# A change to a kernel

A Trainium2 kernel in raw Bass. Each change is traced through the code before it is run; then its result is given, and at the end why.

## The inputs

From the reference program:

~~~python
D_MODEL = 1024
BATCH = 1
SEQ = 256
DEPTH = 1
BRANCH_W = D_MODEL // 2
POOL_WINDOWS = (2, 4, 8, 16)
N_POOL_GROUPS = len(POOL_WINDOWS)
POOL_GROUP_W = BRANCH_W // N_POOL_GROUPS
DILATED_GROUPS = ((128, 1), (512, 4), (2048, 16))
N_ATT_GROUPS = len(DILATED_GROUPS)
HEAD_DIM = 64
HEADS_PER_GROUP = BRANCH_W // HEAD_DIM
N_ATT_HEADS = N_ATT_GROUPS * HEADS_PER_GROUP
QKV_W = N_ATT_HEADS * HEAD_DIM
Q_BLOCK = 128
NUM_BUCKETS = 32
MAX_DISTANCE = 1024
IN_W = 2 * BRANCH_W + 3 * QKV_W + BRANCH_W + 2 * D_MODEL
RMS_EPS = 1e-6
NEG_INF = -1e30
DEPTH_2 = 2
N_MIXERS = 2
N_CONV_LAYERS = (DEPTH_2 + N_MIXERS - 1) // N_MIXERS
N_ATTN_LAYERS = DEPTH_2 // N_MIXERS
CONV_WIDTH = 3
N_HEADS = 16
N_KV_HEADS = 4
HEAD_DIM_2 = D_MODEL // N_HEADS
GROUP = N_HEADS // N_KV_HEADS
WINDOW = 128
BLOCK = 128
NEG_INF_2 = -1e30
N_BUCKETS = 32
MAX_DISTANCE_2 = 128
PEER_HEADS = 8
N_KEYS = 128
N_EXPERTS = N_KEYS * N_KEYS
PEER_TOPK = 16
QUERY_DIM = 256
SUB_DIM = QUERY_DIM // 2
def setup_inputs(seed=0):
    out = dict(first_inputs(seed))
    for name, value in second_inputs(seed + 1).items():
        if name != "x":
            out[name + "_2"] = value
    return out
def setup_inputs(seed=0):
    import zlib
    import numpy as np
    out = dict(_drawn_inputs(seed))
    spreads = {}
    factors = {'b_gate': 8.0,
     'attn_norm_g_2': 8.0,
     'attn_sink_2': 8.0,
     'rel_bias_2': 8.0,
     'ffn_norm_g_2': 8.0,
     'peer_w_q_2': 3.716,
     'peer_subkeys_2': 3.732,
     'peer_u_2': 4.127,
     'peer_v_2': 3.7,
     'final_norm_g_2': 2.873}
    for name, (base, spread) in spreads.items():
        noise = np.random.default_rng([zlib.crc32(name.encode()), seed]).standard_normal(out[name].shape)
        drawn = base * np.exp(spread * noise) if base else spread * noise
        out[name] = __import__('jax').numpy.asarray(drawn.astype(out[name].dtype))
    for name, factor in factors.items():
        out[name] = (out[name] * factor).astype(out[name].dtype)
    return out
~~~

## The kernel

This version passes the check below. Parts that the changes do not touch are left out, as marked.

~~~python
from contextlib import ExitStack
import numpy as np
import concourse.bass as bass
from concourse import mybir
F32 = mybir.dt.float32
U32 = mybir.dt.uint32
ALU = mybir.AluOpType
ACT = mybir.ActivationFunctionType
AX_X = mybir.AxisListType.X
P = 128
SEQ = 256
D = 1024
TILES = SEQ // P
KC = D // P
EPS = 1e-6
MASKED = -1e30
ONE = 1
LOWEST = -3e38
UP = 2.0 ** 26
GUESS = float(0x5f3759df + 2 ** 30)
NEWTON = (3.0, 12.0, 768.0)
BRANCH = 512
A_IN, A_GATE, Q1, K1, V1, B_GATE, G_LOG = 0, 512, 1024, 2560, 4096, 5632, 6144
GROUPS = ((128, 1), (512, 4), (2048, 16))
NG = len(GROUPS)
HEADS1 = 8
HD = 64
POOL_GROUPS = 4
REL = 512
CLASSES = 4
CLASS = SEQ // CLASSES
ROWS1 = REL + 2 * 2 * CLASS
REACH = SEQ + 2
ATT1 = SEQ + 2 * CLASS
PAIRS1 = HEADS1 // 2
HEADS2 = 16
WINDOW2 = 128
# ... lines 38 to 41 left out
UNITS = PEER_HEADS * TILES
# ... lines 43 to 45 left out
RING_ORDERS = ((0, 1, 7, 2, 3, 4, 5, 6, 8), tuple(range(RING)))
# ... lines 47 to 49 left out
PF_NORM, PF_CONV, PF_ATT, PF_POOL, PF_BG, PF_CW = 0, 8, 16, 24, 28, 44
PF_FFN = 68
PF_ALL = 84
C_ID, C_INV, C_IOTA = 0, 128, 1152
# ... lines 54 to 85 left out
def arrival(unit, e):
    turn = RING_ORDERS[0].index(place(unit, e))
# ... lines 88 to 93 left out
def step(norm, tile):
    return NORMS.index((norm, tile)) + 1
def buckets(rel, far):
    n = np.abs(rel)
# ... lines 98 to 112 stand in the diff
    pos = np.arange(SEQ)
    for g in range(POOL_GROUPS):
        half = 1 << g
        count = np.minimum(pos + half - 1, SEQ - 1) - np.maximum(pos - half, 0) + 1
# ... lines 117 to 119 left out
def build(nc, A, out):
    with ExitStack() as ctx:
        def sb(name, shape, dt=F32):
# ... lines 123 to 130 stand in the diff
        x = sb("x", [P, TILES, D])
        xn = sb("xn", [P, TILES, D])
        hT = sb("hT", [P, KC, SEQ])
# ... lines 134 to 140 stand in the diff
        root = sb("root", [P, TILES])
        rinv = sb("rinv", [P, TILES])
        small = sb("small", [P, 64])
        arena = sb("arena", [P, 32128])
# ... lines 145 to 148 left out
        def at(first, *shape):
            n = int(np.prod(shape))
            v = arena[:, first:first + n]
            if len(shape) == 2:
                v = v.rearrange("p (a b) -> p a b", a=shape[0])
            elif len(shape) == 3:
                v = v.rearrange("p (a b c) -> p a b c", a=shape[0], b=shape[1])
            return v
        bias1 = at(0, TILES, HEADS1, ATT1)
        hT4 = at(6144, KC, TILES, 3 * CLASS)
        q1 = at(9216, NG, SEQ)
        k1 = at(9984, NG, SEQ)
        v1 = at(10752, TILES, NG * P)
# ... lines 162 to 170 stand in the diff
        row_diag = at(25616, TILES, P)
        ones = at(25872, P)
        root_row = at(26000, SEQ)
# ... lines 174 to 227 left out
        bias2 = (at(8208, HEADS2, BIAS2), at(14352, HEADS2, BIAS2))
# ... lines 229 to 233 left out
        prob2 = at(27904, 3, 2, BIAS2)
        x_loaded = [sem(f"x_loaded{t}") for t in range(TILES)]
        const_loaded = sem("const_loaded")
# ... lines 237 to 253 stand in the diff
        w4_landed = sem("w4_landed")
        wo2_landed = sem("wo2_landed")
        gain_loaded = sem("gain_loaded")
# ... lines 257 to 259 left out
        chunk_done = [sem(f"chunk_done{b}") for b in range(3)]
# ... lines 261 to 265 left out
        xn_done = sem("xn_done")
        half_turned = sem("half_turned")
        tile_turned = sem("tile_turned")
        tile_turned_act = sem("tile_turned_act")
        tile_turned_dve = sem("tile_turned_dve")
        dve_step = sem("dve_step")
        act_step = sem("act_step")
        q1_copied = sem("q1_copied")
        k1_copied = sem("k1_copied")
# ... lines 275 to 339 left out
        def by_class(v):
            return v.rearrange("p g (a r) -> p g r a", r=CLASSES)
# ... lines 342 to 345 left out
        def by_group(b):
            return flat(b)[:, 0:KC * HEAD_W].rearrange("p (g k c) -> p g k c", g=NG, k=KC)
# ... lines 348 to 373 left out
        def late_columns(i):
            return (psB[:, 0:512], psC[:, 512:1024], psB[:, 512:1024])[i].rearrange("p (m t) -> p m t", m=4)
        def tile_columns(n, t):
            return TURNED_TO[n][t][:].rearrange("p (c t) -> p c t", c=KC)
# ... lines 378 to 398 stand in the diff
                    load_heads(i, b)
            def load(b, use, src):
                if (b, use - 1) in FREED_BY:
                    reader, count = FREED_BY[b, use - 1]
                    sp.wait_ge({"queries": queries_done, "q2": q2_done, "kv2": kv2_done}[reader], count)
                else:
                    sp.wait_ge(chunk_done[b], ONE + done_value(b, use - 1))
                sp.dma_start(wbuf[:, b], src).then_inc(w_landed[b], 16)
# ... lines 407 to 422 left out
            load(0, 8, cols("conv_w_in", 0))
            load(1, 8, cols("conv_w_in", D))
            sp.wait_ge(xn_done, step(1, 1))
# ... lines 426 to 432 stand in the diff
            load(*QUERY_FILLS[0][1], cols("peer_w_q0", 512))
            for c in (2, 3):
                load(*QUERY_FILLS[0][c], cols("peer_w_q0", c * 512))
            load(*Q_FILLS[0], cols("attn_w_qkv", 0))
            load(*KV_FILL, cols("attn_w_qkv", D))
            load(*Q_FILLS[1], cols("attn_w_qkv", 512))
            sp.wait_ge(landed[place(UNITS - 1, TOPK - 1)], arrival(UNITS - 1, TOPK - 1))
            sp.wait_ge(bias2_loaded[0], 16)
# ... lines 441 to 447 stand in the diff
            sp.wait_ge(keys_done, NPARTS)
            sp.dma_start(subk, A["subk"][1].rearrange("p (c n) -> p c n", c=16)).then_inc(subk_loaded, 16)
            load(*QUERY_FILLS[1][0], cols("peer_w_q1", 0))
# ... lines 451 to 457 left out
            sp.wait_ge(xn_done, step(6, 0))
# ... lines 459 to 461 left out
            sp.wait_ge(xn_done, step(6, 1))
            sp.dma_start(out[P:2 * P, 512:D], xn[:, 1, 512:D]).then_inc(out_stored, 16)
            sp.wait_ge(out_stored, 48)
        @block.gpsimd
        def _(pool):
# ... lines 467 to 489 stand in the diff
            pool.dma_start(wpool, A["w_pool"][0].rearrange("g c d -> c g d")).then_inc(wpool_loaded, 16)
            pool.wait_ge(pooled_done, 1)
            nc.gpsimd.memset(cu[:], 0.0).then_inc(pads_zero, 1)
            def gathers(layer):
                if layer:
                    pool.wait_ge(x_added, 7)
                for unit in range(UNITS * layer, UNITS * (layer + 1)):
                    pool.wait_ge(expert_ready, unit + layer + (1 if unit == UNITS * layer else 2))
                    for g in range(UNIT_GROUPS):
                        if unit == UNITS * layer and g == UNIT_GROUPS // 2:
                            pool.wait_ge(expert_ready, unit + layer + 2)
                        for e in range(g * GROUP, (g + 1) * GROUP):
# ... lines 502 to 505 left out
                            if unit == UNITS and e == RING - 2:
                                pool.wait_ge(max2_done, 2 * HEADS2)
                            pool.wait_ge(ring_free, unit * TOPK + e + 1)
                            pool.sem_inc(pool_waited, 1)
                            to, i = ring[:, place(unit, e)], apart_at(unit, e)
# ... lines 511 to 518 left out
                            pool.indirect_dma_start(to[:, 0:D], None, halves, bass.IndirectOffsetOnAxis(ap=half_row[:, 0, i:i + 1], axis=0))\
                                .then_inc(half_landed[i], 16)
                            pool.indirect_dma_start(to[:, D:2 * D], None, halves, bass.IndirectOffsetOnAxis(ap=half_row[:, 1, i:i + 1], axis=0))\
                                .then_inc(landed[place(unit, e)], 16)
# ... lines 523 to 529 stand in the diff
            def norm(k, t):
                nc.scalar.activation(xn[:, t], x[:, t], ACT.Square, accum_out=sumsq[:, t:t + 1]).then_inc(sumsq_done, 1)
            def norm_in_halves(layer):
                act.wait_ge(x_half, layer + 1)
                nc.scalar.activation(xn[:, 1, 0:512], x[:, 1, 0:512], ACT.Square, accum_out=small[:, 56:57]).then_inc(sumsq_half, 1)
                if layer == 0:
                    act.wait_ge(half_turned, 1)
                    for c in range(4):
                        last = nc.scalar.activation(hT[:, c, P:SEQ], tile_columns(3, 1)[:, c], ACT.Copy,
                                                    scale=pf[:, PF_ATT + c:PF_ATT + c + 1])
                    last.then_inc(tile_turned_act, 1)
# ... lines 541 to 565 stand in the diff
                    act.wait_ge(sc1_done, 4 * i)
# ... lines 567 to 576 stand in the diff
                        act.wait_ge(probT1_done, 4 * (i - 1) + u + 1)
                    nc.scalar.activation(prob1[:, u], bank1(u)[:, 0:ATT1], ACT.Exp, bias=small[:, u:u + 1], scale=-1.0,
                                         accum_out=small[:, 4 + u:5 + u]).then_inc(exp1_done, 1)
                act.wait_ge(chunk_done[2], ONE + i + 1)
# ... lines 581 to 587 left out
                nc.scalar.activation(v1[upper, :, 2 * P:3 * P], halves[upper, :, P:2 * P], ACT.Copy).then_inc(v1_copied, 1)
            for n, (b, src, dst) in enumerate(((1, psB, sig_a), (2, psC, sig_b))):
                act.wait_ge(chunk_done[b], ONE + 5)
                nc.scalar.activation(dst, src[:], ACT.Sigmoid).then_inc(sig_done, 1)
            for j in range(2):
                act.wait_ge(merged_done, j) if j else act.wait_ge(gates_done, 2)
                for n, (b, src, dst) in ((1, (1, psB, sig_b)), (0, (0, psA, sig_a))):
                    act.wait_ge(chunk_done[b], ONE + 6 + j)
# ... lines 596 to 600 left out
            for t in range(TILES):
                act.wait_ge(x_added, t + 1)
                norm(1, t)
                act.wait_ge(xn_done, step(1, t))
                norm(2, t)
                turned_out(1, t, PF_CONV)
            act.wait_ge(chunk_done[1], ONE + 9)
            nc.scalar.activation(gate_c, psB[:].rearrange("p (m t) -> p m t", m=4), ACT.Copy).then_inc(gc_copied, 1)
            act.wait_ge(near_done, 1)
            act.wait_ge(conv_done, 1)
            nc.scalar.activation(gate_c[:, :, 0:NEAR], near_columns(psD, NEAR), ACT.Copy).then_inc(gc_copied, 1)
            def softmax_exp(unit):
                act.wait_ge(topk_done, unit + (ONE + 1))
                scale = 1.0 if unit % UNITS else rinv[:, 0:1]
                nc.scalar.activation(gate_e, sel_v, ACT.Exp, bias=small[:, 8:9], scale=scale,
                                     accum_out=small[:, 9:10]).then_inc(gate_exp, 1)
            def first_queries_out(layer):
                q = NPARTS * layer
                products, turned, _ = first_views(layer)
# ... lines 620 to 622 left out
                nc.scalar.activation(turned[:, 0], products[0], ACT.Copy).then_inc(first_queries_copied, 1)
                act.wait_ge(queries_done, q + 1)
                nc.scalar.activation(turned[:, 1], products[1], ACT.Copy).then_inc(pq_copied, 1)
            def first_scores_out(layer):
                _, _, keyed = first_views(layer)
                act.wait_ge(first_lists_read, layer + 1)
                nc.scalar.activation(scores[:, 0, 0:2], keyed, ACT.Copy).then_inc(scores_ready, 1)
            def queries_out(layer, part):
                q = NPARTS * layer + part
                products, turned, _, _ = part_views(layer, part)
# ... lines 633 to 635 left out
                nc.scalar.activation(turned, products, ACT.Copy).then_inc(pq_copied, 1)
            def scores_out(layer, part):
                q = NPARTS * layer + part
                _, _, keyed, kept = part_views(layer, part)
                act.wait_ge(keys_done, q + 1)
                if part < PEER_HEADS:
                    act.wait_ge(xn_done, step(3 + 2 * layer, 0))
                    nc.scalar.activation(kept, keyed, ACT.Copy, scale=rinv[:, 0:1]).then_inc(scores_ready, 1)
                else:
                    nc.scalar.activation(kept, keyed, ACT.Copy).then_inc(scores_ready, 1)
            def keys_out(t):
                to = slice(t * P, (t + 1) * P)
                act.wait_ge(kv2_done, 2 * t + 1)
                nc.scalar.activation(kT2[:, :, to], psA[:, 0:2 * P].rearrange("p (c t) -> p c t", c=2), ACT.Copy).then_inc(k2_copied, 1)
# ... lines 650 to 726 left out
            nc.scalar.activation(gate_c1, late_columns(0), ACT.Copy).then_inc(gc_copied, 1)
            softmax_exp(0)
            peer(0)
            def attend(t):
                def copy_probs(n):
# ... lines 732 to 734 left out
                    nc.scalar.activation(probT2[:, n % 2], psD[:, 0:512], ACT.Copy).then_inc(probT2_copied, 1)
# ... lines 736 to 751 left out
            def last_heads_out():
                for n in range(8 * TILES - LAST_HEADS, 8 * TILES):
                    act.wait_ge(av2_done, n + 1)
                    nc.scalar.activation(hT[:, n % 8, P:2 * P], psD[:, 512:512 + P][:, ::-1], ACT.Copy).then_inc(att2_copied, 1)
# ... lines 756 to 768 left out
        def _(pe):
            mm = nc.tensor.matmul
            def turn(n, t, src, first=0):
                for c in range(first, KC):
                    last = nc.tensor.transpose(tile_columns(n, t)[:, c], src[:, t, c * P:(c + 1) * P], ident)
                last.then_inc(tile_turned, 1)
            def turn_first_half():
                for c in range(KC // 2):
                    last = nc.tensor.transpose(tile_columns(3, 1)[:, c], x[:, 1, c * P:(c + 1) * P], ident)
                last.then_inc(half_turned, 1)
            def turned_in(n, t):
                pe.wait_ge(tile_turned_act, 2 * n + t + 1)
                pe.wait_ge(tile_turned_dve, 2 * n + t + 1)
            def tile_product(dst, b, m, t):
                for k in range(KC):
                    last = mm(dst[:, m * SEQ + t * P:m * SEQ + (t + 1) * P], wbuf[:, b, k, m * P:(m + 1) * P],
                              hT[:, k, t * P:(t + 1) * P], start=(k == 0), stop=(k == KC - 1))
                return last
            def mixer(n, t, j, src, halves=None, first=0, count=KC):
# ... lines 788 to 796 left out
                if t == 1:
                    last.then_inc(chunk_done[b], 1)
                elif j == 1:
                    last.then_inc(mixer_out, 1)
            def columns(dst, b, use, src=hT, k0=0, k1=KC, count=True):
                pe.wait_ge(w_landed[b], landed_value(b, use))
                for m in range(4):
                    for k in range(k0, k1):
                        last = mm(dst[:, m * SEQ:(m + 1) * SEQ], wbuf[:, b, k, m * P:(m + 1) * P], src[:, k - k0],
                                  start=(k == k0), stop=(k == k1 - 1))
# ... lines 807 to 839 stand in the diff
                pe.wait_ge(hT4_done, 1)
                for t in range(TILES):
                    for first, cols_of in ((0, slice(0, 2 * P)), (CLASS, slice(2 * P, 3 * P))):
# ... lines 843 to 845 left out
                last.then_inc(chunk_done[2], 1)
            def scores_of(i, t):
# ... lines 848 to 850 left out
                for a in range(2):
                    rows = slice(HD * a, HD * a + HD)
                    mm(bank1(2 * t + a)[:, 0:SEQ], q1[rows, 0, t * P:(t + 1) * P], k1[rows, 0], start=True, stop=True)
                for r in range(2):
                    for j in range(2):
                        g, own = 1 + (j ^ r), slice((2 * t + r) * CLASS, (2 * t + r + 1) * CLASS)
                        for a in range(2):
                            rows = slice(HD * a, HD * a + HD)
# ... lines 859 to 881 left out
            def attended(i, turned):
# ... lines 883 to 885 left out
                times_v(i, 0)
                turn_probs(i, 2, turned)
# ... lines 888 to 917 stand in the diff
                scores_of(i, 1)
                project_values(i)
# ... lines 920 to 960 left out
            pe.wait_ge(xn_done, step(2, 0))
# ... lines 962 to 966 left out
            pe.wait_ge(xn_done, step(2, 1))
# ... lines 968 to 970 left out
            conv_columns(0, psA, 1, range(4)).then_inc(chunk_done[0], 1)
            conv_columns(1, psB, 1, range(4)).then_inc(chunk_done[1], 1)
# ... lines 973 to 1006 left out
            def queries(layer, part, m):
                q = NPARTS * layer + part
                products, _, _, _ = part_views(layer, part)
# ... lines 1010 to 1016 left out
            def keys(layer, part):
                q = NPARTS * layer + part
                _, turned, keyed, _ = part_views(layer, part)
# ... lines 1020 to 1065 left out
            def attend(t):
                def scores_of(n):
# ... lines 1068 to 1070 left out
                    for a in range(2):
                        rows = slice(a * HD, (a + 1) * HD)
# ... lines 1073 to 1228 left out
        def _(dve):
# ... lines 1230 to 1242 left out
            def root_of(k, t, halves=None):
                m, y, z = meansq[:, t:t + 1], root[:, t:t + 1], rinv[:, t:t + 1]
                if halves is None:
                    dve.wait_ge(sumsq_done, step(k, t))
                    link(nc.vector.tensor_scalar(m, sumsq[:, t:t + 1], -UP / D, -UP * EPS, ALU.mult, ALU.add))
                else:
                    dve.wait_ge(sumsq_half, halves + 1)
                    link(nc.vector.tensor_scalar(small[:, 57:58], small[:, 56:57], -UP / D, -UP * EPS, ALU.mult, ALU.add))
                    dve.wait_ge(sumsq_done, step(k, t))
# ... lines 1252 to 1255 left out
                for n, three in enumerate(NEWTON):
                    to = z if n == len(NEWTON) - 1 else y
                    link(nc.vector.scalar_tensor_tensor(out=z, in0=y, scalar=m, in1=y, op0=ALU.mult, op1=ALU.mult))
                    link(nc.vector.scalar_tensor_tensor(out=to, in0=z, scalar=three, in1=y, op0=ALU.add, op1=ALU.mult))
            def scaled(t, gains, dst, halves=None):
                z = rinv[:, t:t + 1]
                if dst is None:
                    nc.vector.tensor_scalar(row_diag[:, t], ident, z, None, ALU.mult).then_inc(xn_done, 1)
# ... lines 1264 to 1267 left out
                elif gains is not None:
                    dve.wait_ge(gain_loaded, 16 * gains)
# ... lines 1270 to 1276 left out
                        last.then_inc(xn_half, 1)
                last.then_inc(xn_done, 1)
            def norm(k, t, gains, dst, halves=None):
# ... lines 1280 to 1296 stand in the diff
                    dve.wait_ge(mixer_out, n + 1)
                elif n < 2:
                    for b, use in MIXER_FILLS[n]:
                        dve.wait_ge(chunk_done[b], ONE + use + 1)
                else:
                    dve.wait_ge(chunk_done[OUT_FILL[0]], ONE + done_value(*OUT_FILL))
                    dve.wait_ge(out2_done, 1)
# ... lines 1304 to 1332 stand in the diff
                nc.vector.tensor_copy(bias1[:, t, :, 0:SEQ].rearrange("p h (r a) -> p h r a", r=CLASSES), back)
            dve.wait_ge(hank4_loaded, 64)
            for t in range(TILES):
                last = nc.vector.tensor_copy(bias1[:, t, :, SEQ:ATT1].rearrange("p h (j a) -> p h j a", j=2), hank4[:, :, :, ::-1])
            link(last)
            def row_max(i, u):
                t, a = u // 2, u % 2
                dve.wait_ge(sc1_done, 4 * i + 2 * t + 2)
                nc.vector.tensor_tensor_reduce(out=bank1(u)[:, 0:ATT1], in0=bank1(u)[:, 0:ATT1], in1=bias1[:, t, 2 * i + a],
                                               scale=-1.0, scalar=-LOWEST, op0=ALU.add, op1=ALU.min,
# ... lines 1343 to 1364 left out
            for i in range(PAIRS1):
                if i:
                    attended(i - 1, psA)
# ... lines 1368 to 1373 stand in the diff
            def window(dst, src, g, lo, hi, shift):
                left = 1 if shift == 0 else shift
                link(nc.vector.tensor_tensor(dst[:, g:4, PAD + lo:PAD + hi], src[:, g:4, PAD + lo - left:PAD + hi - left],
# ... lines 1377 to 1387 left out
            nc.vector.tensor_tensor(gate_a, psB[:], sig_a, ALU.mult).then_inc(gates_done, 1)
            dve.wait_ge(sig_done, 2)
            nc.vector.tensor_tensor(gate_b, psC[:], sig_b, ALU.mult).then_inc(gates_done, 1)
            dve.wait_ge(gates_done, 2)
            dve.wait_ge(att1_turned, 1)
            nc.vector.tensor_tensor(ybT.rearrange("p m (a q) -> p m a q", q=CLASSES),
                                    psD[:].rearrange("p (m q a) -> p m a q", m=4, q=CLASSES),
                                    gate_b.rearrange("p (m a q) -> p m a q", m=4, q=CLASSES), ALU.mult).then_inc(yb_done, 1)
# ... lines 1396 to 1401 left out
            for j in range(2):
                dve.wait_ge(merge_sig, 2 * j + 2)
                dve.wait_ge(chunk_done[2], ONE + 6 + j)
# ... lines 1405 to 1409 left out
            for t in range(TILES):
                residual(0, t)
                norm(1, t, 1, x)
                dve.wait_ge(xn_done, step(1, t))
# ... lines 1414 to 1427 left out
            dve.wait_ge(chunk_done[2], ONE + 8)
            link(nc.vector.tensor_tensor(cu[:, :, 1:1 + SEQ], psC[:].rearrange("p (m t) -> p m t", m=4), gate_c, ALU.mult))
            taps(0, cu, cacc, SEQ)
            dve.wait_ge(chunk_done[0], ONE + 9)
            nc.vector.tensor_tensor(cT[:, 0:4], psA[:].rearrange("p (m t) -> p m t", m=4), cacc[:], ALU.mult).then_inc(conv_done, 1)
# ... lines 1433 to 1438 left out
            nc.vector.tensor_tensor(cT[:, 4:8, 0:P], near_columns(psB, P), cacc[:, :, 0:P], ALU.mult).then_inc(conv_done, 1)
# ... lines 1440 to 1447 left out
            def peer(layer, attend=None):
# ... lines 1449 to 1457 left out
                def first_lists():
                    _, _, keyed = first_views(layer)
# ... lines 1460 to 1469 left out
                def chosen(r, src, wide, shift):
                    half = slice(8 * r, 8 * r + 8)
# ... lines 1472 to 1633 left out
                nc.vector.tensor_tensor(x[:, 1, 0:512], psB[:, 0:512], x[:, 1, 0:512], ALU.add).then_inc(x_half, 1)
                dve.wait_ge(ring_free, RING + TOPK * (base + UNITS))
                nc.vector.tensor_tensor(x[:, 1, 512:D], psB[:, 512:D], x[:, 1, 512:D], ALU.add).then_inc(x_added, 1)
                if layer:
                    norm(6, 1, 4, xn, halves=1)
            def queries2_out(t, c, src):
                dve.wait_ge(q2_done, 2 * t + c + 1)
                rows = src[:, c * 512:(c + 1) * 512].rearrange("p (j t) -> p j t", j=4)
                to = qT[:, 4 * c:4 * c + 4, t * P:(t + 1) * P]
                if t == 0:
                    nc.vector.tensor_scalar(to, rows[:, :, ::-1], HD ** -0.5, None, ALU.mult).then_inc(q2_copied, 1)
# ... lines 1645 to 1648 left out
            def attend(t):
# ... lines 1650 to 1667 left out
                def heads_out(n):
                    dve.wait_ge(av2_done, n + 1)
                    nc.vector.tensor_copy(hT[:, n % 8, t * P:(t + 1) * P], psD[:, 512:512 + P][:, ::-1]).then_inc(att2_copied, 1)
                dve.wait_ge(bias2_loaded[t], 16)
# ... lines 1672 to 1683 left out
            nc.vector.tensor_scalar(row_diag2, ident, rinv[:, 1:2], None, ALU.mult).then_inc(xn_done, 1)
# ... lines 1685 to 1693 left out
            dve.wait_ge(roots_spread, 2)
# ... lines 1695 to 1700 left out
def kernel(**inputs):
    import concourse.bacc as bacc
    from concourse.bass_utils import run_bass_kernel_spmd
    def raw(name):
# ... lines 1705 to 1711 stand in the diff
    by_pairs = qkv[:, :D].reshape(D, 2, 2, 4, HD).transpose(0, 1, 3, 2, 4).reshape(D, D)
    w_qkv = np.concatenate([by_pairs, qkv[:, D:]], axis=1)
    w_o = wo.reshape(2, 2, 4, HD, D).transpose(0, 2, 1, 3, 4).reshape(D, D)
# ... lines 1715 to 1723 left out
    for i in range(PAIRS1):
        for first in (Q1, K1, V1):
            by_groups = np.stack([w_in[:, :, first + g * 512 + i * P:first + g * 512 + (i + 1) * P] for g in range(NG)], axis=1)
            heads.append((by_groups if first != V1 else by_groups.transpose(0, 2, 1, 3)).reshape(P, KC * HEAD_W))
    arrays["heads"] = np.stack(heads).reshape(PAIRS1, 3, P, KC * HEAD_W)
    arrays["subk"] = np.ascontiguousarray(raw("peer_subkeys_2").transpose(0, 4, 1, 2, 3).reshape(2, P, 16 * NKEYS))
# ... lines 1730 to 1736 stand in the diff
    out = nc.dram_tensor("out", (SEQ, D), F32, kind="ExternalOutput").ap()
    build(nc, aps, out)
    r = run_bass_kernel_spmd(nc, [{f"in_{n}": a for n, a in arrays.items()}], core_ids=[0])
    return r.results[0]["out"].reshape(1, SEQ, D)
~~~

## The check

Each version is built for the chip and then run in the instruction-level simulator with its race detector on. The run must end, and the outputs must be finite and agree with the reference within bounds. A version can fail by a data race, a semaphore race, a deadlock, NaN or inf, wrong values, a read of memory that it has not written, or a refusal by the build. The simulator fills memory that was never written with NaN and refuses most reads of bytes that still belong to an earlier tile.

## Change 1, to the kernel above

~~~diff
--- before.py
+++ after.py
@@ -98,15 +98,17 @@
     nf = np.maximum(n, 1).astype(np.float32)
     large = 8 + (np.log(nf / np.float32(8)) / np.float32(np.log(far / 8)) * np.float32(8)).astype(np.int32)
     return np.where(rel > 0, 16, 0) + np.where(n < 8, n, np.minimum(large, 15))
-def bucket_table():
+def bias_classes():
     rel = (SEQ - 1) - np.arange(REL)
     inside = np.abs(rel) < SEQ
     rows = []
     for n, (window, dil) in enumerate(GROUPS):
         apart = CLASSES * ((CLASS - 1) - np.arange(2 * CLASS)) if n else rel
         rows.append(np.where((np.abs(apart) < SEQ) & (apart % dil == 0) & (np.abs(apart) <= window // 2), buckets(apart, 1024), 32))
-    rows.append(np.where(inside & (np.abs(rel) <= WINDOW2), buckets(-rel, 128), 32))
-    return (np.arange(33)[:, None] == np.concatenate(rows)[None, :]).astype(np.float32)
+    return rows, np.where(inside & (np.abs(rel) <= WINDOW2), buckets(-rel, 128), 32)
+def bias_rows(table, classes):
+    padded = np.concatenate([table, np.full((1, table.shape[1]), MASKED, np.float32)], axis=0)
+    return padded[classes].T
 def constants():
     c = np.zeros((P, C_ALL), np.float32)
     c[:, C_ID:C_ID + P] = np.eye(P)
@@ -123,8 +125,6 @@
             return ctx.enter_context(nc.sbuf_tensor(name, shape, dt))
         def sem(name):
             return ctx.enter_context(nc.semaphore(name))
-        bias_rows1 = nc.dram_tensor("bias_rows1", [HEADS1, ROWS1], F32)
-        bias_rows2 = nc.dram_tensor("bias_rows2", [HEADS2, REL], F32)
         ps = [ctx.enter_context(nc.psum_tensor(f"ps{i}", [P, 1024], F32)) for i in range(4)]
         psA, psB, psC, psD = ps
         wbuf = sb("wbuf", [P, 3, KC, 512])
@@ -134,7 +134,6 @@
         gain_row = sb("gain_row", [P, D])
         pf = sb("pf", [P, PF_ALL])
         const = sb("const", [P, C_ALL])
-        rb = sb("rb", [P, 24 + HEADS2])
         sinks = sb("sinks", [P, HEADS2])
         sumsq = sb("sumsq", [P, TILES])
         meansq = sb("meansq", [P, TILES])
@@ -162,9 +161,6 @@
         prob1 = at(11520, 4, ATT1)
         probT1 = at(13056, 4, 3, P)
         att1 = at(15360, TILES, BRANCH)
-        bucket = at(16384, ROWS1 + REL)
-        row1 = at(18432, ROWS1)
-        row2 = at(19968, REL)
         hank0 = at(20480, HEADS1, REACH)
         hank4 = at(22544, HEADS1, 2, CLASS)
         raw = at(23568, KC, SEQ)
@@ -237,17 +233,15 @@
         ident_loaded = sem("ident_loaded")
         param_loaded = sem("param_loaded")
         sinks_loaded = sem("sinks_loaded")
-        rb_cleared = sem("rb_cleared")
-        rb_loaded = sem("rb_loaded")
         pads_zero = sem("pads_zero")
-        rows_done = sem("rows_done")
-        rows_copied = sem("rows_copied")
-        rows_stored = sem("rows_stored")
+        xT_loaded = [sem(f"xT_loaded{h}") for h in range(2)]
         hank0_loaded = sem("hank0_loaded")
         hank4_loaded = sem("hank4_loaded")
         hT4_done = sem("hT4_done")
         ones_ready = sem("ones_ready")
         roots_spread = sem("roots_spread")
+        raw_act = sem("raw_act")
+        raw_dve = sem("raw_dve")
         hT_scaled = sem("hT_scaled")
         first_landed = [sem(f"first_landed{g}") for g in range(NG)]
         bias2_loaded = [sem(f"bias2_loaded{t}") for t in range(TILES)]
@@ -378,21 +372,27 @@
         block = ctx.enter_context(nc.Block())
         @block.sync
         def _(sp):
-            sp.dma_start(x[:, 0], A["x"][0, 0:P]).then_inc(x_loaded[0], 16)
-            sp.dma_start(const[:, C_ID:C_ID + P], A["const"][:, C_ID:C_ID + P]).then_inc(ident_loaded, 16)
-            sp.dma_start(x[:, 1], A["x"][0, P:2 * P]).then_inc(x_loaded[1], 16)
-            sp.dma_start(pf[:], A["pf"]).then_inc(param_loaded, 16)
             def load_heads(i, b):
                 sp.wait_ge(chunk_done[b], ONE + i)
                 sp.dma_start(flat(b)[:, 0:KC * HEAD_W], A["heads"][i, b]).then_inc(w_landed[b], 16)
-            sp.wait_ge(chunk_done[0], ONE)
-            for g in range(NG):
+            def load_columns(h):
+                half = slice(h * KC // 2, (h + 1) * KC // 2)
+                sp.dma_start(hT[:, half], A["xT"][:, half]).then_inc(xT_loaded[h], 16)
+            def load_first(g):
                 sp.dma_start(flat(0)[:, g * KC * P:(g + 1) * KC * P], A["heads"][0, 0, :, g * KC * P:(g + 1) * KC * P])\
                     .then_inc(first_landed[g], 16)
+            sp.dma_start(pf[:], A["pf"]).then_inc(param_loaded, 16)
+            load_columns(0)
+            load_first(0)
+            load_columns(1)
+            load_first(1)
+            for t in range(TILES):
+                sp.dma_start(x[:, t], A["x"][0, t * P:(t + 1) * P]).then_inc(x_loaded[t], 16)
+            load_first(2)
+            sp.dma_start(const[:, C_ID:C_ID + P], A["const"][:, C_ID:C_ID + P]).then_inc(ident_loaded, 16)
             load_heads(0, 1)
-            sp.dma_start(bucket[0:33], A["bucket"]).then_inc(const_loaded, 16)
+            load_heads(0, 2)
             sp.dma_start(const[:, C_INV:C_ALL], A["const"][:, C_INV:C_ALL]).then_inc(const_loaded, 16)
-            load_heads(0, 2)
             sp.dma_start(gain_row[:], A["final_gain"].partition_broadcast(P)).then_inc(gain_loaded, 16)
             for i in range(1, PAIRS1):
                 for b in range(3):
@@ -426,7 +426,7 @@
             sp.dma_start(subk, A["subk"][0].rearrange("p (c n) -> p c n", c=16)).then_inc(subk_loaded, 16)
             sp.dma_start(gain_row[:], A["ffn_norm_g_2"][0].partition_broadcast(P)).then_inc(gain_loaded, 16)
             sp.dma_start(w4, cols("peer_w_q0", 0)).then_inc(w4_landed, 16)
-            sp.wait_ge(tile_turned, 4)
+            sp.wait_ge(tile_turned, 2)
             sp.dma_start(spare2, last_late[:, 6:8]).then_inc(late_landed[2], 16)
             load(1, 9, cols("conv_w_out", 0))
             load(2, 8, cols("conv_w_out", 512))
@@ -441,7 +441,7 @@
             for c in range(2):
                 sp.wait_ge(ring_free, RING + UNITS * TOPK - (2, 0)[c])
                 sp.dma_start(wo2[c], cols("attn_w_o", c * 512)).then_inc(wo2_landed, 16)
-            sp.dma_start(bias2[1][:, :, 0:SEQ], bass.AP(bias_rows2, 0, [[1, P], [REL, HEADS2], [1, SEQ]])).then_inc(bias2_loaded[1], 16)
+            sp.dma_start(bias2[1][:, :, 0:SEQ], bass.AP(A["bias_rows2"].tensor, 0, [[1, P], [REL, HEADS2], [1, SEQ]])).then_inc(bias2_loaded[1], 16)
             sp.wait_ge(xn_done, step(3, 1))
             sp.dma_start(gain_row[:], A["ffn_norm_g_2"][1].partition_broadcast(P)).then_inc(gain_loaded, 16)
             sp.dma_start(last_gain, A["final_norm_g_2"].partition_broadcast(P)).then_inc(last_gain_loaded, 16)
@@ -467,23 +467,16 @@
             for s in counts_from_one:
                 pool.sem_inc(s, ONE)
             pool.sem_inc(ring_free, RING)
-            nc.gpsimd.memset(rb[:], MASKED).then_inc(rb_cleared, 1)
-            pool.wait_ge(rb_cleared, 1)
-            pool.dma_start(rb[0:32, 0:24], A["rel_bias"]).then_inc(rb_loaded, 16)
-            pool.dma_start(rb[0:32, 24:40], A["rel_bias_2"]).then_inc(rb_loaded, 16)
+            pool.wait_ge(ident_loaded, 16)
             pool.dma_start(sinks[:], A["attn_sink_2"][0].partition_broadcast(P)).then_inc(sinks_loaded, 16)
-            pool.wait_ge(rows_copied, 2)
-            pool.dma_start(bias_rows1.ap(), row1[0:HEADS1, :]).then_inc(rows_stored, 16)
-            pool.dma_start(bias_rows2.ap(), row2[0:HEADS2]).then_inc(rows_stored, 16)
-            pool.wait_ge(rows_stored, 32)
             for r in range(2):
                 half = slice(r * CLASS, (r + 1) * CLASS)
-                pool.dma_start(hank0[half], bass.AP(bias_rows1, r, [[CLASSES, CLASS], [ROWS1, HEADS1], [1, REACH]]))\
+                pool.dma_start(hank0[half], bass.AP(A["bias_rows1"].tensor, r, [[CLASSES, CLASS], [ROWS1, HEADS1], [1, REACH]]))\
                     .then_inc(hank0_loaded, 16)
             for r in range(2):
                 half = slice(r * CLASS, (r + 1) * CLASS)
                 for j in range(2):
-                    pool.dma_start(hank4[half, :, j], bass.AP(bias_rows1, REL + 2 * CLASS * (j ^ r),
+                    pool.dma_start(hank4[half, :, j], bass.AP(A["bias_rows1"].tensor, REL + 2 * CLASS * (j ^ r),
                                                               [[1, CLASS], [ROWS1, HEADS1], [1, CLASS]])).then_inc(hank4_loaded, 16)
             nc.gpsimd.memset(uT[:], 0.0).then_inc(pads_zero, 1)
             pool.wait_ge(att1_done, 16)
@@ -523,7 +516,7 @@
             gathers(0)
             pool.wait_ge(ring_free, RING + UNITS * TOPK - 5)
             pool.wait_ge(landed[place(UNITS - 1, TOPK - 2)], arrival(UNITS - 1, TOPK - 2))
-            pool.dma_start(bias2[0][:, :, 0:SEQ], bass.AP(bias_rows2, P, [[1, P], [REL, HEADS2], [1, SEQ]])).then_inc(bias2_loaded[0], 16)
+            pool.dma_start(bias2[0][:, :, 0:SEQ], bass.AP(A["bias_rows2"].tensor, P, [[1, P], [REL, HEADS2], [1, SEQ]])).then_inc(bias2_loaded[0], 16)
             gathers(1)
         @block.scalar
         def _(act):
@@ -541,25 +534,24 @@
                 act.wait_ge(x_added, (6, 10)[layer])
                 nc.scalar.activation(xn[:, 1, 512:D], x[:, 1, 512:D], ACT.Square, accum_out=sumsq[:, 1:2]).then_inc(sumsq_done, 1)
             def turned_out(n, t, gain):
-                act.wait_ge(tile_turned, 2 * n + t + 1)
+                act.wait_ge(tile_turned, 2 * n + t - 1)
                 src, to = tile_columns(n, t), slice(t * P, (t + 1) * P)
-                into = hT if n else raw
                 if gain is None:
-                    last = nc.scalar.activation(into[:, 0:4, to], src[:, 0:4], ACT.Copy)
+                    last = nc.scalar.activation(hT[:, 0:4, to], src[:, 0:4], ACT.Copy)
                 else:
                     for c in range(4):
-                        last = nc.scalar.activation(into[:, c, to], src[:, c], ACT.Copy, scale=pf[:, gain + c:gain + c + 1])
+                        last = nc.scalar.activation(hT[:, c, to], src[:, c], ACT.Copy, scale=pf[:, gain + c:gain + c + 1])
                 last.then_inc(tile_turned_act, 1)
-            act.wait_ge(x_loaded[0], 16)
-            norm(0, 0)
             act.wait_ge(param_loaded, 16)
+            act.wait_ge(xT_loaded[0], 16)
+            for c in range(0, KC // 2, 2):
+                nc.scalar.activation(raw[:, c], hT[:, c], ACT.Copy, scale=pf[:, PF_NORM + c:PF_NORM + c + 1]).then_inc(raw_act, 1)
+            act.wait_ge(xT_loaded[1], 16)
+            for c in range(KC // 2, KC, 2):
+                nc.scalar.activation(raw[:, c], hT[:, c], ACT.Copy, scale=pf[:, PF_NORM + c:PF_NORM + c + 1]).then_inc(raw_act, 1)
             for t in range(TILES):
-                turned_out(0, t, PF_NORM)
-            act.wait_ge(x_loaded[1], 16)
-            norm(0, 1)
-            act.wait_ge(rows_done, 1)
-            nc.scalar.activation(row1[0:HEADS1, :], psC[0:HEADS1, 0:ROWS1], ACT.Copy).then_inc(rows_copied, 1)
-            nc.scalar.activation(row2[0:HEADS2], psD[0:HEADS2, 0:REL], ACT.Copy).then_inc(rows_copied, 1)
+                act.wait_ge(x_loaded[t], 16)
+                norm(0, t)
             for i in range(PAIRS1):
                 if i:
                     act.wait_ge(chunk_done[0], ONE + i + 1)
@@ -567,10 +559,10 @@
                     nc.scalar.activation(q1.rearrange("p g (r a) -> p g r a", r=CLASSES),
                                          by_class(psA[:, 0:NG * SEQ].rearrange("p (g t) -> p g t", g=NG)), ACT.Copy,
                                          scale=HD ** -0.5).then_inc(q1_copied, 1)
-                act.wait_ge(chunk_done[1], ONE + i + 1)
-                nc.scalar.activation(k1.rearrange("p g (r a) -> p g r a", r=CLASSES),
-                                     by_class(psB[:, 0:NG * SEQ].rearrange("p (g t) -> p g t", g=NG)), ACT.Copy)\
-                    .then_inc(k1_copied, 1)
+                    act.wait_ge(chunk_done[1], ONE + i + 1)
+                    nc.scalar.activation(k1.rearrange("p g (r a) -> p g r a", r=CLASSES),
+                                         by_class(psB[:, 0:NG * SEQ].rearrange("p (g t) -> p g t", g=NG)), ACT.Copy)\
+                        .then_inc(k1_copied, 1)
                 for u in range(4):
                     act.wait_ge(max1_done, 4 * i + u + 1)
                     if i:
@@ -807,33 +799,28 @@
                 if count:
                     last.then_inc(chunk_done[b], 1)
             pe.wait_ge(ones_ready, 1)
-            for _ in range(16):
+            for _ in range(10):
                 mm(psD[:, 0:P], ones, ones, start=True, stop=True)
-            pe.wait_ge(ident_loaded, 16)
-            for t in range(TILES):
-                pe.wait_ge(x_loaded[t], 16)
-                turn(0, t, x)
-            for t in range(TILES):
-                turned_in(0, t)
-            def project(dst, b, i):
+            def project(dst, b, i, src=hT):
                 pe.wait_ge(w_landed[b], landed_value(b, i))
                 for g in range(NG):
                     for k in range(KC):
-                        last = mm(dst[:, g * SEQ:(g + 1) * SEQ], by_group(b)[:, g, k], hT[:, k],
+                        last = mm(dst[:, g * SEQ:(g + 1) * SEQ], by_group(b)[:, g, k], src[:, k],
                                   start=(k == 0), stop=(k == KC - 1))
                 last.then_inc(chunk_done[b], 1)
             def first_queries():
                 for g in range(NG):
                     pe.wait_ge(first_landed[g], 16)
                     for k in range(KC):
+                        if g == 0:
+                            pe.wait_ge(raw_dve if k % 2 else raw_act, k // 2 + 1)
                         last = mm(psA[:, g * SEQ:(g + 1) * SEQ], by_group(0)[:, g, k], raw[:, k],
                                   start=(k == 0), stop=(k == KC - 1))
-                    if g == 1:
-                        pe.wait_ge(xn_done, step(0, 1))
-                        for t in range(TILES):
-                            spread = mm(psD[:, 512 + t * P:512 + (t + 1) * P], ones, row_diag[:, t], start=True, stop=True)
-                        spread.then_inc(roots_spread, 1)
                 last.then_inc(chunk_done[0], 1)
+                pe.wait_ge(xn_done, step(0, 1))
+                for t in range(TILES):
+                    spread = mm(psD[:, 512 + t * P:512 + (t + 1) * P], ones, row_diag[:, t], start=True, stop=True)
+                spread.then_inc(roots_spread, 1)
             def project_values(i):
                 pe.wait_ge(w_landed[2], landed_value(2, i))
                 pe.wait_ge(k1_copied, i + 1)
@@ -888,30 +875,20 @@
                 times_v(i, 1)
                 turn_probs(i, 3, turned)
                 times_v(i, 2)
-            def bias_rows():
-                pe.wait_ge(rb_loaded, 32)
-                pe.wait_ge(const_loaded, 32)
-                mm(psC[0:HEADS1, 0:REL], rb[0:33, 0:HEADS1], bucket[0:33, 0:REL], start=True, stop=True)
-                for n in (1, 2):
-                    mm(psC[0:HEADS1, REL + (n - 1) * 2 * CLASS:REL + n * 2 * CLASS], rb[0:33, 8 * n:8 * n + HEADS1],
-                       bucket[0:33, REL + (n - 1) * 2 * CLASS:REL + n * 2 * CLASS], start=True, stop=True)
-                mm(psD[0:HEADS2, 0:REL], rb[0:33, 24:24 + HEADS2], bucket[0:33, ROWS1:ROWS1 + REL], start=True, stop=True)\
-                    .then_inc(rows_done, 1)
             for i in range(PAIRS1):
                 if i == 0:
                     first_queries()
-                    bias_rows()
-                    pe.wait_ge(hT_scaled, 1)
+                    project(psB, 1, 0, raw)
                 else:
+                    if i == 1:
+                        pe.wait_ge(hT_scaled, 1)
                     project(psA, 0, i)
                     pe.wait_ge(v1_copied, i)
-                project(psB, 1, i)
+                    project(psB, 1, i)
                 pe.wait_ge(q1_copied, i + 1)
                 if i:
                     attended(i - 1, psA)
                 pe.wait_ge(k1_copied, i + 1)
-                if i == 0:
-                    pe.wait_ge(rows_copied, 2)
                 scores_of(i, 0)
                 if i:
                     times_v(i - 1, 3)
@@ -1280,17 +1257,16 @@
                 root_of(k, t, halves)
                 scaled(t, gains, dst, halves)
             def turned_out(n, t, gain):
-                dve.wait_ge(tile_turned, 2 * n + t + 1)
+                dve.wait_ge(tile_turned, 2 * n + t - 1)
                 src, to = tile_columns(n, t), slice(t * P, (t + 1) * P)
-                into = hT if n else raw
                 if gain is None:
-                    last = nc.vector.tensor_copy(into[:, 4:8, to], src[:, 4:8])
+                    last = nc.vector.tensor_copy(hT[:, 4:8, to], src[:, 4:8])
                 elif n in (2, 4):
                     gains = pf[:, gain + 4:gain + 8].unsqueeze(2).to_broadcast([P, 4, P])
-                    last = nc.vector.tensor_tensor(into[:, 4:8, to], src[:, 4:8], gains, ALU.mult)
+                    last = nc.vector.tensor_tensor(hT[:, 4:8, to], src[:, 4:8], gains, ALU.mult)
                 else:
                     for c in range(4, 8):
-                        last = nc.vector.tensor_scalar(into[:, c, to], src[:, c], pf[:, gain + c:gain + c + 1], None, ALU.mult)
+                        last = nc.vector.tensor_scalar(hT[:, c, to], src[:, c], pf[:, gain + c:gain + c + 1], None, ALU.mult)
                 last.then_inc(tile_turned_dve, 1)
             def residual(n, t):
                 if t == 0:
@@ -1304,29 +1280,34 @@
                 nc.vector.tensor_tensor(x[:, t], ps[t][:], x[:, t], ALU.add).then_inc(x_added, 1)
             nc.vector.memset(ones, 1.0).then_inc(ones_ready, 1)
             dve.wait_ge(param_loaded, 16)
-            for t in range(TILES):
-                turned_out(0, t, PF_NORM)
+            for c in range(1, KC, 2):
+                dve.wait_ge(xT_loaded[c // 4], 16)
+                nc.vector.tensor_scalar(raw[:, c], hT[:, c], pf[:, PF_NORM + c:PF_NORM + c + 1], None, ALU.mult).then_inc(raw_dve, 1)
             dve.wait_ge(ident_loaded, 16)
             for t in range(TILES):
                 norm(0, t, None, None)
-            dve.wait_ge(tile_turned_act, 2)
-            dve.wait_ge(tile_turned_dve, 2)
+            def scaled_out(to, src):
+                for g in range(NG):
+                    last = nc.vector.scalar_tensor_tensor(out=to[:, g].rearrange("p (r a) -> p r a", r=CLASSES),
+                                                          in0=src[:, g * SEQ:(g + 1) * SEQ].rearrange("p (a r) -> p r a", r=CLASSES),
+                                                          scalar=HD ** -0.5 if to is q1 else 1.0, in1=root_row.rearrange("p (a r) -> p r a", r=CLASSES),
+                                                          op0=ALU.mult, op1=ALU.mult)
+                return last
+            dve.wait_ge(raw_act, KC // 2)
+            dve.wait_ge(raw_dve, KC // 2)
             dve.wait_ge(roots_spread, 1)
             link(nc.vector.tensor_copy(root_row, psD[:, 512:512 + SEQ]))
             nc.vector.tensor_tensor(hT[:], raw, root_row.unsqueeze(1).to_broadcast([P, KC, SEQ]), ALU.mult).then_inc(hT_scaled, 1)
             dve.wait_ge(chunk_done[0], ONE + 1)
-            for g in range(NG):
-                last = nc.vector.scalar_tensor_tensor(out=q1[:, g].rearrange("p (r a) -> p r a", r=CLASSES),
-                                                      in0=psA[:, g * SEQ:(g + 1) * SEQ].rearrange("p (a r) -> p r a", r=CLASSES),
-                                                      scalar=HD ** -0.5, in1=root_row.rearrange("p (a r) -> p r a", r=CLASSES),
-                                                      op0=ALU.mult, op1=ALU.mult)
-            last.then_inc(q1_copied, 1)
+            scaled_out(q1, psA).then_inc(q1_copied, 1)
             dve.wait_ge(hT_scaled, 1)
             classes = by_class(hT)
             for t in range(TILES):
                 nc.vector.tensor_copy(hT4[:, :, t, 0:P].rearrange("p k (r a) -> p k r a", r=2), classes[:, :, 2 * t:2 * t + 2])
                 last = nc.vector.tensor_copy(hT4[:, :, t, P:3 * CLASS], classes[:, :, 2 * t])
             last.then_inc(hT4_done, 1)
+            dve.wait_ge(chunk_done[1], ONE + 1)
+            scaled_out(k1, psB).then_inc(k1_copied, 1)
             dve.wait_ge(hank0_loaded, 32)
             for t in range(TILES):
                 back = by_class(hank0[:, :, 2 * t:2 * t + SEQ][:, :, ::-1])
@@ -1368,6 +1349,7 @@
                 for u in range(4):
                     row_max(i, u)
             attended(PAIRS1 - 1, psB)
+            dve.wait_ge(const_loaded, 16)
             dve.wait_ge(pads_zero, 1)
             dve.wait_ge(chunk_done[0], ONE + 5)
             link(nc.vector.tensor_copy(uT[:, :, PAD:PAD + SEQ], psA[:].rearrange("p (g t) -> p g t", g=4)))
@@ -1705,7 +1687,7 @@
         return np.ascontiguousarray(inputs[name])
     def feature_columns(v):
         return np.ascontiguousarray(np.reshape(v, (-1, P)).T)
-    arrays = {n: raw(n) for n in ("x", "rel_bias", "w_pool", "final_gain", "attn_sink_2", "rel_bias_2", "ffn_norm_g_2", "final_norm_g_2")}
+    arrays = {n: raw(n) for n in ("x", "w_pool", "final_gain", "attn_sink_2", "ffn_norm_g_2", "final_norm_g_2")}
     for layer in range(2):
         arrays[f"peer_uv{layer}"] = np.concatenate([raw("peer_u_2")[layer], raw("peer_v_2")[layer]], axis=1)
     qkv, wo = raw("attn_w_qkv_2")[0], raw("attn_w_o_2")[0]
@@ -1730,7 +1712,11 @@
     arrays["pf"] = np.concatenate([feature_columns(raw(n)) for n in (
         "norm_gain", "conv_norm_g_2", "attn_norm_g_2", "pool_scale", "b_gate", "conv_w_2", "ffn_norm_g_2")], axis=1)
     arrays["const"] = constants()
-    arrays["bucket"] = bucket_table()
+    classes1, classes2 = bias_classes()
+    arrays["bias_rows1"] = np.ascontiguousarray(np.concatenate([
+        bias_rows(raw("rel_bias")[:, n * HEADS1:(n + 1) * HEADS1], classes1[n]) for n in range(NG)], axis=1))
+    arrays["bias_rows2"] = np.ascontiguousarray(bias_rows(raw("rel_bias_2"), classes2))
+    arrays["xT"] = np.ascontiguousarray(raw("x")[0].T.reshape(KC, P, SEQ).transpose(1, 0, 2))
     nc = bacc.Bacc("TRN2", target_bir_lowering=False, num_devices=1)
     aps = {n: nc.dram_tensor(f"in_{n}", a.shape, mybir.dt.from_np(a.dtype), kind="ExternalInput").ap()
            for n, a in arrays.items()}
~~~

### Trace

1. The diff, hunk by hunk.
 - Host: `bucket_table` becomes `bias_classes`/`bias_rows`. The DRAM scratch tensors, `rb`, `bucket`, `row1` and `row2` go, with semaphores `rb_cleared`, `rb_loaded`, `rows_done`, `rows_copied` and `rows_stored`. New: `xT_loaded[2]`, `raw_act`, `raw_dve`.
 - SP: loads reordered; `A["xT"]` goes into `hT` in halves. The `tile_turned` wait changes from 4 to 2. `bias2[1]` comes from input `bias_rows2`.
 - Pool: bias building removed, `ident_loaded` wait added; hankel loads come from inputs.
 - ACT: `turned_out` waits `2 * n + t - 1`; the n = 0 calls are replaced by scaling `hT` into `raw`; k1 is copied only for i > 0.
 - PE: the n = 0 turns and `turned_in(0, t)` go; `first_queries` waits on `raw_act`/`raw_dve`; the spread moves to its end; pair 0 keys come from `raw`; `bias_rows` goes.
 - DVE: `turned_out` renumbered, n = 0 calls replaced by odd `raw` columns, `scaled_out` for q1 and k1, a `const_loaded` wait.
 - Host: new arrays `bias_rows1`, `bias_rows2`, `xT`.

2. Host shapes. `raw("x")[0].T` is [1024, 256]; `reshape(8, 128, 256).transpose(1, 0, 2)` gives [128, 8, 256], equal to `hT`. `bias_rows1` joins 512 + 128 + 128 = 768 = ROWS1 columns over 8 rows. The largest `hank0` index in a row is 1 + 4*63 + 257 = 510, below 512. For `hank4`, 512 + 128 + 63 + 63 = 766, below 768. `bias_rows2` is 16 x 512; from offset P the largest index is 128 + 127 + 255 = 510. All in bounds, and the inputs are written before the run.

3. Who writes `raw` before PE reads it? ACT does c = 0, 2 after `xT_loaded[0]` and c = 4, 6 after `xT_loaded[1]`; `raw_act` ends at 4. DVE does c = 1, 3, 5, 7 with `xT_loaded[c // 4]` = 0, 0, 1, 1; `raw_dve` ends at 4. PE with k = 0 waits `raw_act >= 1`, k = 1 `raw_dve >= 1`, k = 6 `raw_act >= 4`, k = 7 `raw_dve >= 4`. The counts match column for column, and `project(psB, 1, 0, raw)` follows on the same queue, after all eight.

4. Does the DVE overwrite of `hT` race with ACT reading it? `dve.wait_ge(raw_act, KC // 2)` and `dve.wait_ge(raw_dve, KC // 2)` require 4 and 4, which are every reader of the loaded `hT`. The write then raises `hT_scaled`. PE waits `hT_scaled` at i == 1 before its first `project` from `hT`, and `hT4_done` covers the regrouped copy. Closed.

5. Spread and PSUM. The spread writes `psD[:, 512:768]` after `xn_done >= step(0, 1)`. DVE waits `roots_spread` before copying, and `q1_copied` follows that copy, so `pe.wait_ge(q1_copied, 1)` puts later scores behind the read. psB for pair 0 is read by `scaled_out(k1, psB)` before `k1_copied`; PE waits `k1_copied >= 1` before scores and before the next use of psB. VectorE takes one PSUM input and one SBUF input (`root_row`), within the Trainium skill's limit of one PSUM tensor input.

6. Startup cycle? SP loads `x`, the identity and the heads without compute dependence except `chunk_done[b] >= ONE`, which Pool seeds. ACT computes both norms after `raw`; DVE waits `ident_loaded` and `sumsq_done`, then raises `xn_done`. PE raises `chunk_done[0]` before waiting for `xn_done`. No cycle here.

7. `const_loaded`: formerly two DMAs, now one, and the only printed waiter is the new DVE wait for 16. It stands before the pooling work, so the inverse counts have landed. Removing `bias_rows` took away the former 32 wait with it.

8. Renumbering of the turn semaphores. `turn(n, t, ...)` raises `tile_turned`. With n = 0 gone, turn (1, 0) yields 1 and (1, 1) yields 2. ACT and DVE now wait `2 * n + t - 1`: for (1, 0) 1, for (1, 1) 2, for (2, 0) 3. SP's wait moves from 4 to 2 accordingly. This semaphore is consistent.

9. The matching outputs `tile_turned_act` and `tile_turned_dve`: who raises them? ACT's `turned_out` ends with `last.then_inc(tile_turned_act, 1)` and DVE's likewise. Formerly n = 0 gave two each, so after (1, 0) the value was 3, after (1, 1) 4. Now the two calls with n = 0 are gone: the new column scaling raises `raw_act` and `raw_dve` instead. After (1, 0) the value is 1, after (1, 1) 2, after (2, 0) 3.

10. Who waits on them? The printed PE helper is
 `pe.wait_ge(tile_turned_act, 2 * n + t + 1)` and `pe.wait_ge(tile_turned_dve, 2 * n + t + 1)`. No hunk covers these lines: the hunk offsets before (567 to 559) and after (807 to 799) both equal minus 8, so nothing between changed. For (1, 0) it asks for 3 against 1; for (1, 1) 4 against 2. Could a seed make up two? The old DVE code waited plain `tile_turned_act` 2 after two n = 0 turns, which carries no ONE, and no printed line adds any.

11. Could a later turn fill the gap? Value 3 needs `turned_out(2, 0)`, which waits `tile_turned >= 3`, raised by a PE turn of the next layer input. In PE order that turn comes after the convolution products, which need the (1, t) columns of `hT`. If PE sits in `turned_in(1, 0)`, that turn is never issued. ACT and DVE then wait for PE, and SP and Pool behind them.

12. Is `turned_in` called with n = 1? The call sites after `pe.wait_ge(xn_done, step(2, 0))` are in lines left out. The helper takes n as an argument, and PE must order `hT` writes by ACT and DVE before reading them in `conv_columns`; the only removed call used n = 0, so the helper's formula has meaning only for remaining calls with n >= 1. An uncalled helper would leave the question open, but no other printed PE wait covers those columns.

13. Weighing: the early path, bounds and PSUM reuse close. The unmatched helper asks for two increments that this version no longer makes, on every schedule. The forecast is that the run reaches the convolution section and PE waits for ever; remaining doubt rests on the unseen call sites.

Verdict before the run: it deadlocks (chance of passing: 10 in 100).

### Result

The version deadlocked.

~~~text
DeadlockException: Deadlock detected!
simulate(): machine quiescent with 14 timeline(s) still parked — deadlock:
  Core 0: PE waits for ACT, ACT waits for PE.
  Core 0: PE is stuck at I-6722 (EventSemaphore, just before kernel.py:776): tile_turned_act (Sem141) is 1 and must be >= 3. ACT I-2952 (Activation, kernel.py:543) would add 1, but comes 3 instructions after I-2949, where ACT is stuck; 6 more instructions would add to it.
  Core 0: ACT is stuck at I-2949 (Activation, kernel.py:543): tile_turned (Sem140) is 1 and must
~~~

## Trying a fix

Steps 9 and 10 found this fault: PE at line 776 has `tile_turned_act` at 1 and needs 3, the value `2 * n + t + 1` gives for (1, 0). The `tile_turned_dve` line carries the same stale count. Both need `2 * n + t - 1`, as in `turned_out`.

~~~diff
--- before.py
+++ after.py
@@ -770,6 +770,6 @@
                 last.then_inc(half_turned, 1)
             def turned_in(n, t):
-                pe.wait_ge(tile_turned_act, 2 * n + t + 1)
-                pe.wait_ge(tile_turned_dve, 2 * n + t + 1)
+                pe.wait_ge(tile_turned_act, 2 * n + t - 1)
+                pe.wait_ge(tile_turned_dve, 2 * n + t - 1)
             def tile_product(dst, b, m, t):
                 for k in range(KC):
~~~

For (1, 0) the waits become 1 and for (1, 1) they become 2, exactly what ACT and DVE have raised by then, and later turns keep the same offset. PE still waits for every column written. The risk is an absolute count of these semaphores in a left-out line, or a race in the later layers that the deadlock hid. The renumbered producers and the early path look closed, so passing is likely. Chance of passing: 87 in 100.

The patched version passed the check.

The run confirms that lowering the two `turned_in` waits by two is enough for the check; the patched version was not run on a chip. The patch cures the fault: each wait again follows the copies it guards. It gives up no overlap and no part of the change. The patch lowered both lines together, so no run shows what the `tile_turned_dve` line does alone.

## Why change 1 failed

A wait for at least a count must ask for no fewer increments than those made up to and including the copies it guards, and for no more than can arrive while the waiter is held. Here `turned_in(1, 0)` asked for 3 when 1 had been made, and the other two could come only from copies of turns that TensorE had yet to issue. Before the change, the n = 0 turns supplied the first two increments of each semaphore.

The code and the message decide this. The Trainium skill's page on debugging hangs lists unsatisfiable semaphore waits as a cause, so a chip would hang too (not run).

The trace in hindsight. The forecast was right. Steps 9 and 10 hold and decided it. Step 12 rested on left-out call sites of `turned_in`; the result settles that doubt, since TensorE is held at the wait for 3 that `turned_in` makes for (1, 0). By the patch's line numbers, line 776 is the product in `tile_product` that follows this wait, and the wait itself is at line 772. Step 11 leaned on unseen TensorE order for the later turn. The message shows the stop earlier still: ScalarE is held with `tile_turned` at 1, so already the (1, 1) turn is missing. The patched version passed, so no second fault stood behind the deadlock in this check.

To carry over. When a change removes the first rounds of increments on counting semaphores, recompute every wait on each of them, including those in helpers on other engines that the diff does not touch.
